# A change to a kernel

A Trainium2 kernel in Tile. Each change is traced through the code before it is run; then its result is given, and at the end why.

## The inputs

From the reference program:

~~~python
D_MODEL = 1024
BATCH = 1
SEQ = 256
DEPTH = 2
N_META = 16
BLOCK = 128
PAD = BLOCK - N_META
ROPE_THETA = 10000.0
NORM_EPS = 1e-6
MASK_VALUE = -1e30
MLA_HEADS = 8
MLA_Q_LORA = 256
MLA_KV_LORA = 128
MLA_NOPE = 64
MLA_ROPE = 32
MLA_V = 64
MLA_QK = MLA_NOPE + MLA_ROPE
SB_HEADS = 8
SB_HEAD_DIM = 64
DIFF_HEADS = 4
DIFF_HEAD_DIM = 64
DIFF_V_DIM = 2 * DIFF_HEAD_DIM
N_BRANCHES = 3
MLA_OUT = MLA_HEADS * MLA_V
SB_OUT = SB_HEADS * SB_HEAD_DIM
DIFF_QK = DIFF_HEADS * 2 * DIFF_HEAD_DIM
DIFF_OUT = DIFF_HEADS * DIFF_V_DIM
BRANCH_WIDTH = MLA_OUT + SB_OUT + DIFF_OUT
D_FF = 4 * D_MODEL
IN_SIZES = (MLA_Q_LORA, MLA_KV_LORA, MLA_ROPE,
            SB_OUT, SB_OUT, SB_OUT,
            DIFF_QK, DIFF_QK, DIFF_OUT,
            N_BRANCHES * D_MODEL)
IN_COLS = sum(IN_SIZES)
MOBA_HEAD_DIM = 128
MOBA_HEADS = D_MODEL // (2 * MOBA_HEAD_DIM)
MOBA_BLOCK = 256
MOBA_TOPK = 3
MOBA_QBLOCK = 32
GLA_DV = 128
GLA_HEADS = D_MODEL // (2 * GLA_DV)
GLA_DK = GLA_DV // 2
def setup_inputs(seed=0):
    out = dict(first_inputs(seed))
    for name, value in second_inputs(seed + 1).items():
        if name != "x":
            out[name + "_2"] = value
    return out
def setup_inputs(seed=0):
    import zlib
    import numpy as np
    out = dict(_drawn_inputs(seed))
    spreads = {}
    factors = {'mla_cq_norm_g': 8.0,
     'mla_ckv_norm_g': 6.136,
     'mla_q_norm_g': 8.0,
     'mla_k_norm_g': 7.693,
     'diff_q_norm_g': 3.447,
     'diff_k_norm_g': 3.57,
     'diff_out_norm_g': 3.11,
     'gate_b': 6.011,
     'rpe_bias_2': 10.772,
     'ev_gk_b_2': 8.0,
     'ev_norm_2': 27.923,
     'od_a_log_2': 3.989,
     'od_norm_2': 34.313}
    for name, (base, spread) in spreads.items():
        noise = np.random.default_rng([zlib.crc32(name.encode()), seed]).standard_normal(out[name].shape)
        drawn = base * np.exp(spread * noise) if base else spread * noise
        out[name] = __import__('jax').numpy.asarray(drawn.astype(out[name].dtype))
    for name, factor in factors.items():
        out[name] = (out[name] * factor).astype(out[name].dtype)
    return out
~~~

## The kernel

This version passes the check below. Parts that the changes do not touch are left out, as marked.

~~~python
import math
from contextlib import ExitStack
from itertools import chain, cycle
import numpy as np
import concourse.bass as bass
import concourse.tile as tile
from concourse import mybir
F32 = mybir.dt.float32
F32R = mybir.dt.float32r
BF16 = mybir.dt.bfloat16
I32 = mybir.dt.int32
AF = mybir.ActivationFunctionType
ALU = mybir.AluOpType
AX = mybir.AxisListType
PSUM = bass.MemoryType.PSUM
MUL, ADD, SUB, MAX = ALU.mult, ALU.add, ALU.subtract, ALU.max
LNEXP, EXPTANH, SILU = "natural_log_exp_and_others", "exp_and_others", "silu_and_others"
TABLED = (AF.Exp, AF.Ln, AF.Tanh, AF.Silu)
D = 1024
KD = 8
T = 272
S = 256
NM = 16
NEG = -1e30
EPS = 1e-6
ALPHA = float(4 ** 0.25)
NX = 28
NF = 4
# ... lines 29 to 34 stand in the diff
    k, m = w.shape
    return w.reshape(k // 128, 128, m // 128, 128).transpose(2, 1, 0, 3)
def colvec(v):
    return v.reshape(-1, 128).T
def constants():
    f = np.float32
    eye = np.eye(128, dtype=f)
    c = {}
    c["ident"] = eye
    k, j = np.meshgrid(np.arange(128), np.arange(128), indexing="ij")
    c["nsuf"] = np.where(k >= j, f(-1), f(0))
    c["nones"] = np.full((128, 128), -1, f)
    c["ones"] = np.ones((128, 128), f)
    c["mcaus"] = np.where(j <= k, f(0), f(NEG))
    c["mstrT"] = np.where(k < j, f(0), f(NEG))
    r64 = np.zeros((128, 128), f)
    for b in range(2):
        for i in range(32):
            r64[b * 64 + 32 + i, b * 64 + i] = -1
            r64[b * 64 + i, b * 64 + 32 + i] = 1
    c["r64"] = r64
    r32 = np.zeros((128, 128), f)
    for b in range(4):
        for i in range(16):
            r32[b * 32 + 16 + i, b * 32 + i] = -1
            r32[b * 32 + i, b * 32 + 16 + i] = 1
    c["r32"] = r32
    pos = np.concatenate([np.arange(144, 272), np.arange(16, 144), np.arange(16)]).astype(f)
    for d, nm in ((32, "32"), (64, "64")):
        half = d // 2
        inv = np.exp(f(-math.log(10000.0)) * (f(2.0) * np.arange(half, dtype=f) / f(d))).astype(f)
# ... lines 66 to 79 left out
    on = np.zeros((128, 240), f)
# ... lines 81 to 88 left out
    sq = np.zeros((128, 10, 8), f)
    for p in range(128):
        for ch in range(4):
            sq[p, ch, 2 * ch + p // 64] = 1
            sq[p, 6 + ch, 2 * ch + p // 64] = 1
        for ch in range(2):
            sq[p, 4 + ch, 4 * ch + p // 32] = 1
    c["selq"] = sq.reshape(128, 80)
# ... lines 97 to 107 left out
def constants2():
# ... lines 109 to 111 left out
    c["ident"] = np.eye(128, dtype=f)
    c["ones"] = np.ones((128, 128), f)
    same = k // 64 == j // 64
# ... lines 115 to 126 left out
    c["iotax"] = np.tile(np.arange(NX, dtype=f), (128, 1))
    c["offx"] = np.tile(64 * (np.arange(NX, dtype=f) + 1), (128, 1))
# ... lines 129 to 139 left out
    same = k // 64 == j // 64
# ... lines 141 to 151 left out
def constants_odd():
# ... lines 153 to 161 left out
    half = np.zeros((128, 128), f)
    half[0:8, :64] = 1
    half[32:40, 64:] = 1
    c["half"] = half
    return c
def masks2():
# ... lines 168 to 170 left out
    c["ident"] = np.eye(128, dtype=f)
# ... lines 172 to 185 left out
SMALL2 = [("ada_b", 96), ("lmg", 16), ("lmb", 16), ("lfg", 16), ("lfb", 16), ("gkb", 2), ("evn", 1),
          ("conv", 96), ("odn", 1), ("alog", 1), ("dtb", 1), ("rb", 128), ("rpe", 4), ("gkw", 256)]
def layout2(f, o):
# ... lines 189 to 194 left out
    d = {
        "ada_b": t2(f["ada_b_2"]), "lmg": t2(f["ln_mix_g_2"]), "lmb": t2(f["ln_mix_b_2"]),
        "lfg": t2(f["ln_ffn_g_2"]), "lfb": t2(f["ln_ffn_b_2"]),
# ... lines 198 to 220 left out
    o["router"] = f["moe_router_w_2"].reshape(2, 8, 128, 64).transpose(0, 2, 1, 3)
# ... lines 222 to 229 left out
def prep(i):
# ... lines 231 to 255 left out
    sm = []
    for l in range(2):
# ... lines 258 to 261 left out
        sm += [colvec(f["ln1_g"][l]), colvec(f["mla_cq_norm_g"][l]), colvec(f["mla_ckv_norm_g"][l]),
# ... lines 263 to 266 left out
    o["small"] = np.concatenate(sm, 1)
# ... lines 268 to 273 left out
SM_W = sum(n for _, n in SM_NAMES)
class Prog:
    def __init__(self, tc, ap, dbg=None):
        self.tc, self.nc, self.ap, self.dbg = tc, tc.nc, ap, dbg or {}
        self.cur_set, self.in_set, self.ln, self.affs = None, [], None, 0
# ... lines 279 to 285 left out
    def act(self, out, src, func, **k):
        i = self.nc.scalar.activation(out, src, func, **k).ins
        if func in TABLED and not self.tc.in_control_flow:
            if self.cur_set:
                self.after(i, self.cur_set)
            self.in_set.append(i)
# ... lines 292 to 294 left out
    def act_set(self, name):
        p = self.nc.scalar.preload_act_table_set(name).ins
        for i in self.in_set or ([self.cur_set] if self.cur_set else []):
            self.after(p, i)
        self.cur_set, self.in_set = p, []
# ... lines 300 to 307 left out
        lo = self.p_whl.tile([128, 1024], F32R, name="wlo")
        self.split(hi[:, :n], lo[:, :n], raw[:, :n])
        return hi, lo
    def lin(self, ps, w, xh, xl, nk, first=True, last=True, k0=0):
        hi, lo = w
        for k in range(k0, nk):
            c = slice(k * 128, (k + 1) * 128)
            self.mm(ps, hi[:, c], xh(k), first and k == k0, False)
            self.mm(ps, hi[:, c], xl(k), False, False)
        for k in range(k0, nk):
            self.mm(ps, lo[:, k * 128:(k + 1) * 128], xh(k), False, last and k == nk - 1)
    def rsq(self, out, ps, scale, newton=False, eps=EPS):
        nc = self.nc
        n = [ps.shape[0], ps.shape[1]]
        if not newton:
            self.act(out, ps, AF.Ln, scale=scale, bias=self.eps[:n[0]])
            self.act(out, out, AF.Exp, scale=-0.5)
            return
        v = self.p_tmp.tile([128, T], F32, name="rs_v", tag="t")[:n[0], :n[1]]
        if isinstance(eps, float):
            nc.vector.tensor_scalar(v, ps, scale, eps, op0=MUL, op1=ADD)
        else:
            nc.vector.scalar_tensor_tensor(v, ps, scale, eps, op0=MUL, op1=ADD)
        self.rsqrt(out, v)
    def rsqrt(self, out, v):
        nc = self.nc
# ... lines 334 to 343 stand in the diff
            t = self.pool(ctx, "out", 1).tile([128, KD, S], F32, name="out")
            for k in range(KD):
                self.scaled_by(self.nc.vector, t[:, k], self.x[:, k], gb, k)
                if k % chunk == chunk - 1:
                    eng.dma_start(out=self.ap[name][:, k - chunk + 1:k + 1], in_=t[:, k - chunk + 1:k + 1])
    def dump(self, name):
        if name in self.dbg:
            self.store(name, 8, self.nc.gpsimd)
    def pool(self, ctx, name, bufs, **k):
        return ctx.enter_context(self.tc.tile_pool(name=name, bufs=bufs, reuse_waits="tile", **k))
    def load_consts(self, pool, name, table):
        off, w = pack(table)
        t = pool.tile([128, w], F32, name=name)
        self.nc.scalar.dma_start(out=t, in_=self.ap[name])
        return {n: t[:, o:o + w] for n, (o, w) in off.items()}
    def load_masks(self, pool, tmp, name, table):
        off, w = pack(table)
        raw = tmp.tile([128, 1024], F32, name="wraw")[:, :w]
        self.nc.scalar.dma_start(out=raw, in_=self.ap[name])
        t = pool.tile([128, w], BF16, name=name)
        self.nc.vector.tensor_copy(t, raw)
        return {n: t[:, o:o + w] for n, (o, w) in off.items()}
    def setup(self, ctx):
        nc, ap = self.nc, self.ap
        self.p_res = self.pool(ctx, "res", 1)
        self.eps = self.p_res.tile([128, 1], F32, name="eps")
# ... lines 370 to 378 left out
    def pools1(self, ctx):
        nc, ap = self.nc, self.ap
        P = lambda *a, **k: self.pool(ctx, *a, **k)
# ... lines 382 to 394 left out
        self.act_set(SILU)
        self.act(self.cb, self.cb, AF.Silu)
        self.act_set(LNEXP)
# ... lines 398 to 402 left out
        sm = self.p_c.tile([128, 2 * SM_W], F32, name="sm")
        nc.scalar.dma_start(out=sm, in_=ap["small"])
        self.c = self.load_consts(self.p_c, "cst", CONST)
        self.sm = []
        off = 0
        for l in range(2):
            d = {}
            for n, w in SM_NAMES:
                d[n] = sm[:, off:off + w]
                off += w
            self.sm.append(d)
        self.identb = self.p_c.tile([128, 128], BF16, name="identb")
        nc.vector.tensor_copy(self.identb, self.c["ident"])
# ... lines 416 to 418 left out
    def scaled(self, g, N):
# ... lines 420 to 427 left out
        for k in range(KD):
            sq = self.p_tmp3.tile([128, T], F32, name="sq")[:, :N]
            self.act(sq, self.xT[:, k, :N], AF.Square)
            self.mm(ss, self.c["ones"], sq, k == 0, k == KD - 1)
# ... lines 432 to 434 left out
    def transpose_v(self, src, heads, dv, groups):
        nc = self.nc
        v = self.p_v.tile([128, 2, 512], F32, name="v")
        for t in range(2):
            ps = self.ps_s.tile([128, 512], F32, name="s")
            for c in range(4):
                nc.tensor.transpose(ps[:, c * 128:(c + 1) * 128], src[:, c, t * 128:(t + 1) * 128], self.c["ident"])
# ... lines 442 to 446 left out
        for c in range(4):
            g = c * groups // 4
            nc.tensor.transpose(ps[:n, c * 128:(c + 1) * 128], z[:, c, g * n:(g + 1) * n], self.c["ident"])
# ... lines 450 to 460 left out
    def block1(self, l):
        nc, c, sm = self.nc, self.c, self.sm[l]
        ap = self.ap
        last = l == 1
        N = S if last else T
        one, tmp, tmp3 = self.p_one, self.p_tmp, self.p_tmp3
        hh, hl, ms = self.scaled(sm["ln1"], T)
# ... lines 468 to 484 left out
        def small_norm(raw, ps_list, g, n, dim):
            ss = self.ps_s.tile([128, 512], F32, name="s")[:, :n]
            m = len(ps_list)
            for j, ps in enumerate(ps_list):
                nc.vector.tensor_copy(raw[:, j, :n], ps)
                sq = tmp3.tile([128, T], F32, name="sq")[:, :n]
                self.act(sq, ps, AF.Square)
                self.mm(ss, c["ones"], sq, j == 0, j == m - 1)
# ... lines 493 to 500 left out
        small_norm(cq, [proj("cq", 0, N), proj("cq", 1, N)], sm["cqg"], N, 256)
# ... lines 502 to 505 left out
        small_norm(ckv, [proj("ckv", 0, T)], sm["ckvg"], T, 128)
        self.split(ckh, ckl, ckv)
        tiles = [(0, 128), (128, 128)] + ([] if last else [(256, 16)])
        class Sums:
            def __init__(q, bank, sel0, row, scaled):
                q.row = slice(row, row + 8)
                q.k = bank[q.row, :T]
                q.q = bank[:, 400 + 24 * (row > 0):424 + 24 * (row > 0)]
# ... lines 514 to 516 left out
            def key(q, ps, j, rows=128):
                sq = tmp3.tile([128, T], F32, name="sq")
                self.act(sq[:rows], ps[:rows], AF.Square)
                self.mm(q.k, c["selk"][:rows, j * 8:(j + 1) * 8], sq[:rows], False, False)
            def query(q, ps, j):
                sq = tmp3.tile([128, T], F32, name="sq")[:, :N]
                self.act(sq, ps, AF.Square)
                w = c["selq"][:, (q.sel0 + j) * 8:(q.sel0 + j + 1) * 8]
                for ti, (t0, tn) in enumerate(tiles):
                    self.mm(q.q[:tn, ti * 8:ti * 8 + 8], sq[:, t0:t0 + tn], w, False, False)
# ... lines 527 to 538 left out
            def keys(q, dim):
                rk = tmp.tile([40, T], F32, name="rk", tag="t")[q.row]
                self.rsq(rk, q.k, 1.0 / dim, newton=True, eps=q.eps[1])
                def spread(h, n):
                    ps = self.ps_s.tile([128, 512], F32, name="s")[:, :T]
                    w = 128 // n
                    for i in range(n):
                        self.mm(ps[w * i:w * i + w], c["ident"][q.row, q.row.start + h + i:q.row.start + h + i + 1].to_broadcast([8, w]), rk)
# ... lines 547 to 561 left out
        bank = self.ps_q.tile([128, 512], F32, name="k")
        nc.vector.memset(bank[:40, :T], 0.0)
        nc.vector.memset(bank[:, 400:448], 0.0)
        sa = Sums(bank, 0, 0, False)
        sd = Sums(bank, 6, 32, True)
# ... lines 567 to 569 left out
        nc.vector.tensor_scalar(t, t, sm["krg"], None, op0=MUL)
        rope(krr, t, 32, T)
        dq = self.p_qk.tile([128, 4, T], F32, name="dq", tag="q")
        for j in range(4):
# ... lines 574 to 576 left out
            nc.vector.tensor_scalar(t, ps, sm["dqg"], None, op0=MUL)
# ... lines 578 to 581 left out
        for j in range(8):
            ps = self.ps_mm.tile([128, 512], F32, name="mm")[:, :T]
            self.lin(ps, (wu[0][:, j * 128:], wu[1][:, j * 128:]), lambda k: ckh[:, 0], lambda k: ckl[:, 0], 1)
            if j < 4:
                sa.key(ps, j)
                self.act(kn[:, j], ps, AF.Copy, scale=sm["kng"])
# ... lines 588 to 592 left out
        for j in range(6):
# ... lines 594 to 598 left out
            if j < 4:
                for i in range(2):
                    p = slice(64 * i, 64 * i + 64)
                    self.act(qa[:64, 2 * j + i, :N], ps[p], AF.Copy, scale=sm["qng"][p])
            else:
                t = tmp3.tile([128, T], F32, name="pre", tag="f")[:, :N]
                self.act(t, ps, AF.Copy, scale=sm["qrg"])
# ... lines 606 to 621 left out
        def softmax(rq, g, score):
            P, sums = {}, {}
            for ti, (t0, tn) in enumerate(tiles):
                rs4 = rq[:tn, ti, 4 * g:4 * g + 4]
                mx = tmp.tile([128, 4], F32, name="mx")[:tn]
                sums[ti] = s4 = tmp.tile([128, 4], F32, name="sm%d" % ti)[:tn]
# ... lines 628 to 652 left out
        def pv(P, v, g, hg, dv):
# ... lines 654 to 656 left out
            x0 = self.p_P.tile([128, 4, 256], F32, name="pt0")
            xm = self.p_P.tile([64, T], F32, name="ptm")
            ident = c["ident"]
            ps = self.ps_a.tile([128, 512], F32, name="a")
            for j in range(hg):
                nc.tensor.transpose(ps[:, j * 128:(j + 1) * 128], P[0][:, j, 0:128], ident)
            nc.vector.tensor_copy(x1[:, :hg].rearrange("p a b -> p (a b)"), ps[:, :hg * 128])
            for i in range(hg // 2):
                ps = self.ps_a.tile([128, 512], F32, name="a")
                for j in range(4):
                    nc.tensor.transpose(ps[:, j * 128:(j + 1) * 128], P[j % 2][:, i * 2 + j // 2, 128:256], ident)
                self.act(x0[:, i * 2:i * 2 + 2].rearrange("p a b -> p (a b)"), ps, AF.Copy)
            ps = self.ps_a.tile([128, 512], F32, name="a")[:, :T]
            for ti, (t0, tn) in enumerate(tiles):
# ... lines 671 to 673 left out
                nc.tensor.transpose(ps[:hm, t0:t0 + tn], m, ident[:tn, :tn])
            nc.vector.tensor_copy(xm[:hm, :N], ps[:hm, :N])
            for ch in range(2 * g, 2 * g + 2):
                o = self.ps_a.tile([128, 512], F32, name="a")[:, :N]
                for h in range(hg * g, hg * g + hg):
# ... lines 679 to 683 left out
                    self.mm(o[r:r + dv, 0:256], vt[:, 1, cs], x0[:, h - hg * g], False, False)
                    self.mm(o[r:r + dv, 0:128], vt[:, 0, cs], x1[:, h - hg * g], False, True)
                yield ch, o
        def attn_mla():
            def score(ps, h, t0, tn, k0, kn_, start, stop):
                self.mm(ps, qa[:, h, t0:t0 + tn], ka[:, h, k0:k0 + kn_], start, stop)
            for g in range(2):
# ... lines 691 to 695 left out
                if not last:
# ... lines 697 to 699 left out
        def attn_diff():
            def score(ps, m, t0, tn, k0, kn_, start, stop):
                self.mm(ps, dq[:, m // 2, t0:t0 + tn], self.kpad[:, m, k0:k0 + kn_], start, stop)
            for g in range(2):
# ... lines 704 to 715 left out
                for ch, o in pv(P, v_c, g, 2, 128):
                    s2 = tmp3.tile([128, T], F32, name="sq")[:, :N]
                    self.act(s2, o, AF.Square)
# ... lines 719 to 727 left out
        nc.vector.tensor_scalar(ngb, sm["gb"], -1.0, None, op0=MUL)
        acc = one.tile([128, KD, T], F32, name="acc", tag="qa")
# ... lines 730 to 740 left out
        def merge(b):
            g1 = gate(b, 0)
            for m in range(8):
# ... lines 744 to 749 left out
                dst = g if b else acc[:, m, :N]
                nc.vector.tensor_tensor(dst, g, ps, op=MUL)
                if b:
                    nc.gpsimd.tensor_tensor(acc[:, m, :N], acc[:, m, :N], g, op=ADD)
        dk = self.p_P.tile([128, 4, T], F32, name="dk", tag="dk")
        for j in range(4):
# ... lines 756 to 758 left out
            self.act(t, ps, AF.Copy, scale=sm["dkg"])
# ... lines 760 to 773 left out
        for j in range(2):
            nc.vector.tensor_tensor(pr[:, j:j + 1], sm["lam"][:64, 2 * j:2 * j + 1], sm["lam"][:64, 2 * j + 1:2 * j + 2], op=MUL)
# ... lines 776 to 783 left out
        nc.vector.tensor_scalar(dog, sm["dog"], 1.0 - lam_init, None, op0=MUL)
        attn_diff()
        sq = self.p_qk.tile([128, 4, T], F32, name="sbq", tag="q")
        for j in range(4):
            nc.vector.scalar_tensor_tensor(sq[:, j, :N], proj("sbq", j, N), 0.125, rs[:, :N], op0=MUL, op1=MUL)
# ... lines 789 to 805 left out
        for j in range(4):
            self.mm(zm, kbd[:, j], sq[:, j, :N], j == 0, j == 3 and last)
        if not last:
# ... lines 809 to 819 left out
        for h in range(8):
            j = h // 2
            z = self.ps_a.tile([128, 512], F32, name="a")[:, :384]
            self.mm(z[:, 0:128], sk[:, h, 0:128], sq[:, j, 0:128], True, False)
            self.mm(z[:, 0:128], self.identb, self.mb["mstrT"], False, False)
            self.mm(z[:, 128:384], sk[:, h, 128:256], sq[:, j, 0:256], False, False)
# ... lines 826 to 850 left out
        for m in range(8):
            self.act(mh[:, m, :N], acc[:, m, :N], AF.Copy, scale=-1.0)
            nc.vector.scalar_tensor_tensor(ml[:, m, :N], acc[:, m, :N], -1.0, mh[:, m, :N].bitcast(F32), op0=MUL, op1=SUB)
# ... lines 854 to 858 left out
        hh, hl, ms = self.scaled(sm["ln2"], N)
# ... lines 860 to 897 left out
    def pools2(self, ctx, nw, name, table):
        P = lambda *a, **k: self.pool(ctx, *a, **k)
# ... lines 900 to 906 left out
        consts = self.load_consts(self.p_one, name, table)
# ... lines 908 to 918 left out
            else:
                v.tensor_copy(g, mul)
            if add is None:
                v.memset(b, 0.0)
            else:
                v.tensor_copy(b, add)
            return g, b
        for o, i in zip((g, b), self.ln):
            if isinstance(mul, float):
                v.tensor_scalar(o, i, mul, None, op0=MUL)
            else:
                v.tensor_tensor(o, i, mul, op=MUL)
        if add is not None:
            v.tensor_tensor(b, b, add, op=ADD)
        return g, b
    def scaled_by(self, eng, out, src, gb, k):
        eng.tensor_scalar(out, src, gb[0][:, k:k + 1], gb[1][:, k:k + 1], op0=MUL, op1=ADD)
    def router(self, l):
        nc, m = self.nc, self.modT[l]
        self.gb2 = self.affine(m[:, 32:40], m[:, 24:32])
        rw = self.rw[:, l]
        ra = self.p_one.tile([128, KD, 64], F32, name="rwa", tag=self.cst)
        nc.vector.tensor_tensor(ra, rw, self.gb2[0][:, :, None].to_broadcast([128, KD, 64]), op=MUL)
        ps = self.ps_s.tile([128, 512], F32, name="s")[:, :64]
        for k in range(KD):
            self.mm(ps, self.gb2[1][:, k:k + 1].to_broadcast([128, 128]), rw[:, k], k == 0, k == KD - 1)
# ... lines 945 to 951 stand in the diff
            self.mm(ps, ones, t[:, k], k == 0, k == KD - 1)
# ... lines 953 to 962 stand in the diff
        if router:
            lg = bank()
            for j in range(2):
                for k in range(KD):
                    self.mm(lg[:, j * 64:j * 64 + 64], t[:, k, toks[j]], router[0][:, k], k == 0, k == KD - 1)
        self.rsq(rs, ss, 1.0 / D, newton=True, eps=1e-5)
        if router:
            for j in range(2):
                self.mm(lg[:, 128 + j:129 + j], rs[0:1, toks[j]], ones[0:1, 0:1])
            rc = self.p_c2.tile([128, 2], F32, name="rc")
            nc.vector.tensor_copy(rc, lg[:, 128:130])
            self.lg = self.p_c2.tile([128, 2, 64], F32, name="lg")
            for j in range(2):
                nc.vector.scalar_tensor_tensor(self.lg[:, j], lg[:, j * 64:j * 64 + 64], rc[:, j:j + 1], router[1],
                                               op0=MUL, op1=ADD)
        for k in range(0, KD, 2):
            nc.vector.tensor_tensor(self.x[:, k:k + 2], t[:, k:k + 2], rs[:, None, :].to_broadcast([128, 2, S]), op=MUL)
        self.ln = (g, b)
    def halves(self):
        a, b = slice(0, 128), slice(128, 256)
        return ((a, b), (b, a)) if self.rot else ((slice(0, S), slice(0, S)),)
    def mixer_in(self, l):
        nc = self.nc
        hh = self.p_one.tile([128, KD, S], F32R, name="hh", tag="hh")
        hl = self.p_one.tile([128, KD, S], F32R, name="hl", tag="hl")
        gb = self.affine(self.modT[l][:, 8:16], self.modT[l][:, 0:8])
# ... lines 989 to 999 left out
    def mixer_out(self, l, w, oh, ol):
# ... lines 1001 to 1009 left out
        router = self.router(l)
        head = []
        for m in range(2):
            wt = self.wload(w[m].rearrange("p k c -> p (k c)"), 1024)
            ps = self.ps_mm.tile([128, 512], F32, name="mm")[:, :S]
            self.lin(ps, wt, lambda k: oh[:, k], lambda k: ol[:, k], 4, last=False)
            head.append((ps, wt))
# ... lines 1017 to 1024 left out
        self.layer_norm(t, g, b, lambda: self.ps_s.tile([128, 512], F32, name="s")[:, :S], router=router)
    def gated_norm(self, o, w, gate, oh, ol):
        nc = self.nc
        sq = self.p_tmp3.tile([128, T], F32, name="sq")[:, :S]
        self.act(sq, o, AF.Square)
        ss = self.ps_s.tile([128, 512], F32, name="s")[:, :S]
        self.mm(ss, self.c2["ones"], sq)
        rs = self.p_tmp.tile([128, T], F32, name="gnr", tag="t")[:, :S]
        self.rsq(rs, ss, 1.0 / 128)
        of = self.p_tmp3.tile([128, T], F32, name="of", tag="f")[:, :S]
        nc.vector.scalar_tensor_tensor(of, o, w, rs, op0=MUL, op1=MUL)
        nc.vector.tensor_tensor(of, of, gate, op=MUL)
        self.split(oh, ol, of)
    def mixer_even(self, l):
        nc, ap, c, sm = self.nc, self.ap, self.c2, self.sm2
        with ExitStack() as ctx:
            ce = self.pools2(ctx, 3, "cste", CONSTE)
            P = lambda *a, **k: self.pool(ctx, *a, **k)
# ... lines 1043 to 1048 left out
            ident = c["ident"]
            ps = A()[:4, :384]
            self.mm(ps, sm["rpe"][:32], ce["rpeoh"][:32])
# ... lines 1052 to 1063 left out
            self.act_set(SILU)
            for j in range(4):
                self.act(silu[:, j], proj(W[20 + j]), AF.Silu)
            self.act_set(LNEXP)
# ... lines 1068 to 1078 left out
            def values(base):
# ... lines 1080 to 1083 left out
                for t in range(2):
                    ps = A()
                    for j in range(4):
                        nc.tensor.transpose(ps[:, j * 128:(j + 1) * 128], vT[:, j, t * 128:(t + 1) * 128], ident)
# ... lines 1088 to 1091 left out
            for j in range(2):
                self.mm(ps[:, j * S:(j + 1) * S], sm["gkw"][:16, j * 128:(j + 1) * 128], glr)
            u = one.tile([128, 2, S], F32, name="u")
            for j in range(2):
                self.act(u[:, j], ps[:, j * S:(j + 1) * S], AF.Identity, bias=sm["gkb"][:, j:j + 1])
# ... lines 1097 to 1103 left out
            for t in range(2):
                for j in range(2):
                    nc.tensor.transpose(ps[:, t * S + j * 128:t * S + (j + 1) * 128], u[:, j, t * 128:(t + 1) * 128], ident)
# ... lines 1107 to 1128 left out
            for t in range(2):
                for j in range(2):
                    nc.tensor.transpose(ps[:, t * S + j * 128:t * S + (j + 1) * 128], gk[:, j, t * 128:(t + 1) * 128], ident)
# ... lines 1132 to 1134 left out
            for t in range(2):
# ... lines 1136 to 1142 left out
                at.append(a)
# ... lines 1144 to 1160 left out
            for h in range(4):
# ... lines 1162 to 1166 left out
                self.gated_norm(o, sm["evn"], silu[:, h], oh[:, 4 + h], ol[:, 4 + h])
# ... lines 1168 to 1172 left out
            for h in range(4):
# ... lines 1174 to 1189 left out
                nc.tensor.transpose(ps[:, 0:128], Pt[0], ident)
                nc.tensor.transpose(ps[:, 128:256], Pt[1][:, 0:128], ident)
                nc.tensor.transpose(ps[:, 256:384], Pt[1][:, 128:256], ident)
# ... lines 1193 to 1200 left out
    def mixer_odd(self, l):
        nc, ap, c, sm, mb = self.nc, self.ap, self.c2, self.sm2, self.mb2
        v = nc.vector
        with ExitStack() as ctx:
            co = self.pools2(ctx, 3, "csto", CONSTO)
            P = lambda *a, **k: self.pool(ctx, *a, **k)
# ... lines 1207 to 1214 left out
            ident = c["ident"]
# ... lines 1216 to 1222 left out
            self.act(br[32:40], ps[32:40], AF.Identity, bias=sm["dtb"][32:40])
# ... lines 1224 to 1227 left out
            self.act(ea[32:40], sm["alog"][32:40], AF.Exp)
# ... lines 1229 to 1232 left out
            self.act_set(EXPTANH)
            lb, gn, gc, ek, beta, bge = (til(n, [128, 2, 8]) for n in ("lb", "gn", "gc", "ek", "beta", "bge"))
            ps = A()[:, :32]
            for t in range(2):
                nc.tensor.transpose(ps[:, t * 8:t * 8 + 8], lr[:8, toks(t)], ident[:8, :8])
                nc.tensor.transpose(ps[:, 16 + t * 8:24 + t * 8], gl[:, toks(t)], ident[:8, :8])
# ... lines 1239 to 1256 left out
            for t in range(2):
                nc.tensor.transpose(rows[:, toks(t)], gc[:, t], ident)
            gcr = one.tile([8, S], F32, name="gcr", tag="br")
            v.tensor_copy(gcr, rows)
            R = [til("R%d" % t, [128, 8, 64]) for t in range(2)]
            for t in range(2):
                nc.gpsimd.memset(R[t], 0.0)
                for i in range(2):
                    B8 = [8, 8, 64]
                    v.scalar_tensor_tensor(R[t][32 * i:32 * i + 8], rows[:, None, t * 128 + 64 * i:t * 128 + 64 * i + 64].to_broadcast(B8),
                                           -1.0, ident[:8, :8, None].to_broadcast(B8), op0=MUL, op1=MUL)
            identr = til("identr", [128, 16], F32R)
            v.tensor_copy(identr, ident[:, :16])
# ... lines 1270 to 1283 left out
            def inverse(t):
# ... lines 1285 to 1287 left out
                self.mm(ps, co["half"], f2(R[t]))
# ... lines 1289 to 1332 left out
            def conv(j):
# ... lines 1334 to 1338 left out
                w = sm["conv"][:, 4 * j:4 * j + 4]
# ... lines 1340 to 1343 left out
            def silu2(dst, a):
                th = tmp3.tile([128, T], F32, name="th", tag="sq")[:, :S]
                self.act(th, a, AF.Tanh, scale=0.5)
                v.scalar_tensor_tensor(dst, th, 1.0, a, op0=ADD, op1=MUL)
            def square(ss, x, h):
                sq = tmp3.tile([128, T], F32, name="sq")[:, :S]
                self.act(sq, x, AF.Square)
                self.mm(ss, c["selrow"][:, 15 - h:23 - h], sq, h == 0, h == 7)
# ... lines 1352 to 1360 left out
            self.act_set(LNEXP)
            unit(ss)
            self.act_set(EXPTANH)
# ... lines 1364 to 1366 left out
            def filler():
# ... lines 1368 to 1371 left out
                self.act_set(LNEXP)
                unit(ssq)
                self.act_set(EXPTANH)
# ... lines 1375 to 1409 left out
            for t in range(2):
                for g in range(2):
# ... lines 1412 to 1414 left out
                    for j in range(4):
                        nc.tensor.transpose(ps[:, j * 128:(j + 1) * 128], kT[:, 4 * g + j, toks(t)], ident)
# ... lines 1417 to 1421 left out
                    for j in range(4):
                        nc.tensor.transpose(ps[:, j * 128:(j + 1) * 128], vT[:, 4 * g + j, toks(t)], ident)
# ... lines 1424 to 1441 left out
            v.tensor_scalar(hodn, sm["odn"], 0.5, None, op0=MUL)
            def norm(t, g):
                gs = slice(4 * g, 4 * g + 4)
                o = oT[:, gs, toks(t)]
                sq = p_i.tile([128, 4, 128], F32, name="gsq", tag="iC")
                self.act(sq, o, AF.Square)
                ps = A()
                self.mm(ps, c["ones"], f2(sq))
# ... lines 1450 to 1501 left out
            for t in range(2):
                ch = [(i, *rows(2 * t + i)[1:], slice(t * 128 + 64 * i, t * 128 + 64 * i + 64)) for i in range(2)]
                for g, hs4 in quad:
# ... lines 1505 to 1526 left out
                    elif t and g == 0:
                        self.act_set(LNEXP)
# ... lines 1529 to 1534 left out
    def moe(self, l):
        nc, ap, c, sm = self.nc, self.ap, self.c2, self.sm2
        ident, m = c["ident"], self.modT[l]
        with ExitStack() as ctx:
            P = lambda *a, **k: self.pool(ctx, *a, **k)
            one, p_d, p_h, p_x, p_o, p_r = P("mone", 1), P("dd", 2), P("hh", 2), P("xg", 2), P("acc", 1), P("rt", 1)
# ... lines 1541 to 1547 left out
            bank = lambda: ps_y.tile([128, 512], F32, name="y")
            self.act_set(SILU)
            shared = self.eload([ap["sh"][l]], (0, 1))[0]
            ahead = [self.eload([ap["moe"][l, j] for j in range(2)])]
            shared += self.eload([ap["sh"][l]], (2,))[0]
            ahead += [self.eload([ap["moe"][l, e + j] for j in range(2)]) for e in range(2, NF, 2)]
            acc = p_o.tile([128, KD, S], F32, name="acc")
            hNh = one.tile([128, 2, D], F32R, name="hNh")
            hNl = one.tile([128, 2, D], F32R, name="hNl")
            h2 = p_x.tile([128, KD, S], F32, name="xg")
# ... lines 1558 to 1563 left out
            R = {}
            route = self.route(l, self.lg, p_r, A, R)
            next(route)
            for t in range(2):
                for g in range(2):
                    ps = bank()
                    for j in range(4):
                        nc.tensor.transpose(ps[:, j * 128:(j + 1) * 128], h2[:, 4 * g + j, t * 128:(t + 1) * 128], ident)
                    cs = slice(g * 512, (g + 1) * 512)
                    self.split(hNh[:, t, cs], hNl[:, t, cs], ps)
            gb = self.affine(ALPHA)
            for k in range(KD):
                self.scaled_by(nc.gpsimd, acc[:, k], self.x[:, k], gb, k)
            self.g2 = m[:, 40:48]
            s = []
            def up(j):
                u = ps_u.tile([128, 512], F32, name="u")
                for i in range(2):
                    o = i * 256 + j * 128
                    for k in range(KD):
                        self.mm(u[:, i * S:(i + 1) * S], shared[k // 4][:, k % 4 * 512 + o:k % 4 * 512 + o + 128], h2[:, k],
                                k == 0, k == KD - 1)
                s.append(p_h.tile([128, S], F32, name="sd%d" % j, bufs=1))
                self.act(s[j], u[:, 0:S], AF.Silu)
                nc.vector.tensor_tensor(s[j], s[j], u[:, S:2 * S], op=MUL)
            up(0)
            def down(half):
                for q in (2 * half, 2 * half + 1):
                    o = A()
                    for i in range(2):
                        cs = (2 * q + i) * 128
                        for k in range(2):
                            self.mm(o[:, i * S:(i + 1) * S], shared[2][:, k * 1024 + cs:k * 1024 + cs + 128], s[k], k == 0, k == 1)
                    self.combine(acc, q, o)
# ... lines 1598 to 1604 stand in the diff
            self.nc.vector.scalar_tensor_tensor(acc[:, k], o[:, i * S:(i + 1) * S], self.g2[:, k:k + 1], acc[:, k],
                                                op0=MUL, op1=ADD)
    def eload(self, srcs, parts=(0, 1, 2)):
        ws = [[] for _ in srcs]
        for i in parts:
            for w, src in zip(ws, srcs):
                t = self.p_ew.tile([128, 2048], F32, name="ew", tag="ew%d" % next(self.slots))
                self.last_load = self.nc.sync.dma_start(out=t, in_=src[:, 2048 * i:2048 * i + 2048]).ins
                w.append(t)
        return ws
    def route(self, l, lg, p, A, R):
        nc, c, sm, mb = self.nc, self.c2, self.sm2, self.mb2
        v = nc.vector
        ident = c["ident"]
        til = lambda name, shape, dt=F32: p.tile(shape, dt, name=name)
        sc, sel = til("sc", [128, 2, 64]), til("sel", [128, 2, 64])
        f2 = lambda a: a.rearrange("p a b -> p (a b)")
        self.act(f2(sc), f2(lg), AF.Tanh, scale=0.5)
        v.tensor_scalar(f2(sc), f2(sc), 0.5, 0.5, op0=MUL, op1=ADD)
        v.tensor_tensor(sel, sc, sm["rb"][:, 64 * l:64 * l + 64][:, None, :].to_broadcast([128, 2, 64]), op=ADD)
        m8 = til("m8", [128, 2, 8, 8])
        for t in range(2):
            for g in range(8):
                v.max(out=m8[:, t, g], in_=sel[:, t, 8 * g:8 * g + 8])
        gs, gm = til("gs", [128, 2, 8]), til("gm", [128, 2, 8])
        v.tensor_tensor(gs, m8[:, :, :, 0], m8[:, :, :, 1], op=ADD)
# ... lines 1631 to 1651 left out
        ws = til("ws", [128, 2])
        v.tensor_reduce(ws, W, AX.X, ADD)
        v.tensor_scalar(ws, ws, 1e-20, None, op0=ADD)
        v.reciprocal(ws, ws)
        for t in range(2):
            v.tensor_scalar(W[:, t], W[:, t], ws[:, t:t + 1], 2.5, op0=MUL, op1=MUL)
# ... lines 1658 to 1666 left out
        for t in range(2):
            ts = slice(t * 128, (t + 1) * 128)
            nc.tensor.transpose(ps[:, ts], pp[:, t], ident)
            nc.tensor.transpose(pw[:, ts], W[:, t], ident)
# ... lines 1671 to 1674 left out
        R.update(pp=pp, ppb=ppb, WT=WT)
# ... lines 1676 to 1696 left out
        R.update(pps=pps, Rm=Rm, Rb=Rb, ids=ids)
# ... lines 1698 to 1710 left out
        st, en, Sx = til("st", [64, 1]), til("en", [64, 1]), til("Sx", [64, NX])
        v.tensor_copy(st, ps[:, 0:1])
        v.tensor_tensor(en, st, n, op=ADD)
        v.tensor_scalar(Sx, c["iotax"][:64], st, None, op0=ALU.is_ge)
        v.scalar_tensor_tensor(Sx, c["iotax"][:64], en, Sx, op0=ALU.is_lt, op1=MUL)
        v.scalar_tensor_tensor(st, st, 64.0, big, op0=MUL, op1=SUB)
        po = til("po", [64, S])
        v.tensor_scalar(po, ppT, st, None, op0=ADD)
        ps = A()[:, :2 * NX]
        for t in range(2):
            self.mm(ps[:, t * NX:(t + 1) * NX], po[:, t * 128:(t + 1) * 128], Sx)
        ppx = til("ppx", [128, 2, NX])
        v.tensor_tensor(ppx, ps.rearrange("p (a b) -> p a b", a=2), c["offx"][:, None, :].to_broadcast([128, 2, NX]), op=SUB)
        ps = A()
        self.mm(ps[:NX, 0:S], Sx, po)
        self.mm(ps[:NX, S:2 * S], Sx, WT)
        ppxT, WTx = til("ppxT", [NX, S]), til("WTx", [NX, S])
        v.tensor_scalar(ppxT, ps[:NX, 0:S], c["offxp"][:NX], None, op0=SUB)
        v.tensor_copy(WTx, ps[:NX, S:2 * S])
        ps = A()[:1, :32]
        self.mm(ps[:, 0:NX], c["ecol"][:64, 0:1], Sx)
        self.mm(ps[:, NX:NX + 1], c["ecol"][:64, 1:2], n)
        idx = til("idx", [1, 32], I32)
        v.tensor_copy(idx[:, :NX + 1], ps[:, :NX + 1])
        R.update(ppx=ppx, ppxT=ppxT, WTx=WTx, idx=idx)
        yield
    def experts(self, l, R, route, acc, hNh, hNl, ahead, pools, up, down):
        nc, ap, c = self.nc, self.ap, self.c2
        ident = c["ident"]
# ... lines 1740 to 1746 stand in the diff
        def gather(col, cap):
            n = col.shape[2]
            w = n * cap
            Dm = p_d.tile([128, 2, 256], F32R, name="D")[:, :, :w].rearrange("p t (n s) -> p t n s", n=n)
            B = [128, 2, n, cap]
            nc.vector.tensor_tensor(Dm, c["iota1"][:, None, None, :cap].to_broadcast(B), col[:, :, :, None].to_broadcast(B),
                                    op=ALU.is_equal)
            xg = p_x.tile([128, KD, 256], F32, name="xg")
            for g in range(4):
                ps = ps_c.tile([128, 512], F32, name="o")
                for i in range(2):
                    k = 2 * g + i
                    for t in range(2):
                        for part in (hNh, hNl):
                            self.mm(ps[:, i * w:(i + 1) * w], part[:, t, k * 128:(k + 1) * 128],
                                    Dm[:, t].rearrange("p a b -> p (a b)"), t == 0 and part is hNh, t == 1 and part is hNl)
                dst = xg[:, 2 * g:2 * g + 2, :w]
                src = ps[:, :2 * w].rearrange("p (a b) -> p a b", a=2)
                if g % 2:
                    nc.vector.tensor_copy(dst, src)
                else:
                    self.act(dst, src, AF.Copy)
            return xg
        def block(xg, x0, ws, sel, places, weights, last=None):
            n = len(ws)
            m = 128 // n
            bc = ps_b.tile([128, 512], F32, name="b")
            for j, (sp, sw) in enumerate(sel):
                o = slice(m * j, m * j + m)
                B = [sp.shape[0], m]
                self.mm(bc[o, 0:S], sp.to_broadcast(B), places)
                self.mm(bc[o, S:2 * S], sw.to_broadcast(B), weights)
            C = p_h.tile([128, S], F32R, name="C")
            nc.vector.tensor_scalar(C, bc[:, 0:S], c["iotap%d" % n], None, op0=ALU.is_equal)
            wj = p_h.tile([128, S], F32, name="wj")
            rw = p_h.tile([128, 1], F32, name="rw")
            nc.vector.scalar_tensor_tensor(wj, C.bitcast(F32), 1.0, bc[:, S:2 * S], op0=MUL, op1=MUL, accum_out=rw)
            u = ps_u.tile([128, 512], F32, name="u")
            for k in range(KD):
                for j in range(n):
                    self.mm(u[m * j:m * j + m], xg[:, k, x0 + m * j:x0 + m * j + m],
                            ws[j][k // 4][:, (k % 4) * 512:(k % 4 + 1) * 512], k == 0, k == KD - 1)
# ... lines 1789 to 1791 left out
            if last:
                last(0)
            tp = ps_b.tile([128, 512], F32, name="b")[:, :256]
            for k in range(2):
                nc.tensor.transpose(tp[:, k * 128:(k + 1) * 128], s[:, k * 128:(k + 1) * 128], ident)
            hT = p_h.tile([128, 2, 128], F32, name="hT")
            self.act(hT.rearrange("p a b -> p (a b)"), tp, AF.Copy)
            if last:
                last(1)
            yy = []
            for q in range(2):
                yh = p_y.tile([128, 512], F32R, name="yh%d" % q)
                yl = p_y.tile([128, 512], F32R, name="yl%d" % q)
                yy.append((yh, yl))
                y = ps_y.tile([128, 512], F32, name="y")
                for k in range(2):
                    for j in range(n):
                        o = k * 1024 + q * 512
                        self.mm(y[m * j:m * j + m], hT[:, k, m * j:m * j + m], ws[j][2][:, o:o + 512], k == 0, k == 1)
                self.split(yh, yl, y)
            def finish(half):
                for q in (2 * half, 2 * half + 1):
                    o = ps_c.tile([128, 512], F32, name="o")
                    yh, yl = yy[half]
                    for i in range(2):
                        cs = slice((2 * q + i) % 4 * 128, ((2 * q + i) % 4 + 1) * 128)
                        self.mm(o[:, i * S:(i + 1) * S], yh[:, cs], C, True, False)
                        self.mm(o[:, i * S:(i + 1) * S], yl[:, cs], C, False, True)
                    self.combine(acc, q, o)
            return finish
        b, p, q = NF, NF + NB, NF + NB + NP
        two = [[(r, r + 1), (r + 2, r + 3)] for r in range(p, q, 4)]
        four = [[tuple(range(r, r + 4)), tuple(range(r + 4, r + 8))] for r in range(q, 64, 8)]
        groups = [[(r, r + 1), (r + 2, r + 3)] for r in range(0, NF, 4)]
        groups += [four[0], [(b,), (b + 1,)], four[1], [(b + 2,), (b + 3,)], four[2], two[0], two[1], four[3], two[2], four[4], two[3]]
# ... lines 1827 to 1832 stand in the diff
                ws = ahead.pop(0) if ahead else self.eload([dynamic(R["ids"], r) for r in u])
                if n in (0, 4):
                    next(route)
                def between(half, i=i, j=j, n=n, end=last):
                    if end:
                        end(half)
                    if n == 0 and half == 0:
                        up(1)
                    if n == 2:
                        down(half)
                    if half and j and i + 1 < len(groups):
# ... lines 1844 to 1862 stand in the diff
            self.setup(ctx)
            self.xT = self.p_res.tile([128, KD, T], F32, name="xT")
            self.x = self.xT[:, :, :S]
            ph = self.dbg.get("phases", "1aemom")
            self.rot = "1" in ph
            if "1" in ph:
                with ExitStack() as c1:
                    self.pools1(c1)
                    for l in range(2):
                        self.block1(l)
            else:
                nc.sync.dma_start(out=self.x, in_=ap["xin"])
            with ExitStack() as c2:
                self.p_c2 = self.pool(c2, "c2", 1)
                self.c2 = self.load_consts(self.p_c2, "cst2", CONST2)
                with ExitStack() as c3:
                    self.mb2 = self.load_masks(self.p_c2, self.pool(c3, "mtmp", 1), "masks2", MASKS2)
                self.identb2 = self.mb2["ident"]
                self.rw = self.p_c2.tile([128, 2, KD, 64], F32, name="rw")
                for l in range(2):
                    nc.scalar.dma_start(out=self.rw[:, l], in_=ap["router"][l])
                if "e" in ph:
                    self.mixer_even(0)
                    self.dump("dbg_mix0")
                if "m" in ph:
                    self.moe(0)
# ... lines 1889 to 1908 left out
~~~

## The check

Each version is built for the chip and then run in the instruction-level simulator with its race detector on. The run must end, and the outputs must be finite and agree with the reference within bounds. A version can fail by a data race, a semaphore race, a deadlock, NaN or inf, wrong values, a read of memory that it has not written, or a refusal by the build. The simulator fills memory that was never written with NaN and refuses most reads of bytes that still belong to an earlier tile. Tile gives a tile its slot at its first write; tiles of one tag take their slots in the order in which the code first writes them, while other ready work may be reordered; a deadlock over slots is found when the kernel is built.

## Change 1, to the kernel above

~~~diff
--- before.py
+++ after.py
@@ -29,6 +29,7 @@
 NW = 14
 NB = 4
 NP = 16
+MORE = 6
 def _cols(a):
     return np.ascontiguousarray(a)
 def tchunks(w):
@@ -334,10 +335,9 @@
         y = self.p_tmp.tile([128, T], F32, name="rs_y", tag="t")[:v.shape[0], :v.shape[1]]
         self.act(y, v, AF.Ln)
         self.act(y, y, AF.Exp, scale=-0.5)
-        nc.vector.tensor_tensor(v, v, y, op=MUL)
-        nc.vector.tensor_tensor(v, v, y, op=MUL)
-        nc.vector.tensor_scalar(v, v, -0.5, 1.5, op0=MUL, op1=ADD)
-        nc.vector.tensor_tensor(out, y, v, op=MUL)
+        self.act(out, y, AF.Square)
+        nc.vector.scalar_tensor_tensor(v, v, -0.5, out, op0=MUL, op1=MUL)
+        nc.vector.scalar_tensor_tensor(out, v, 1.5, y, op0=ADD, op1=MUL)
     def store(self, name, chunk, eng):
         gb = self.affine(1.0)
         with ExitStack() as ctx:
@@ -945,7 +945,7 @@
         rb = self.p_c2.tile([128, 64], F32, name="rbias")
         nc.vector.tensor_copy(rb, ps)
         return ra, rb
-    def layer_norm(self, t, g, b, bank, table=False, router=None):
+    def layer_norm(self, t, g, b, bank, router=None):
         nc, ones = self.nc, self.c2["ones"]
         ps, ss = bank(), bank()
         for k in range(KD):
@@ -953,10 +953,7 @@
         for k in range(KD):
             nc.vector.scalar_tensor_tensor(t[:, k], ps, -1.0 / D, t[:, k], op0=MUL, op1=ADD)
             sq = self.p_tmp3.tile([128, T], F32, name="sq")[:, :S]
-            i = nc.scalar.activation(sq, t[:, k], AF.Square).ins
-            if table and k == 0:
-                self.in_set.append(i)
-                self.act_set(LNEXP)
+            self.act(sq, t[:, k], AF.Square)
             self.mm(ss, ones, sq, k == 0, k == KD - 1)
         rs = self.p_tmp.tile([128, T], F32, name="lnr", tag="t")[:, :S]
         toks = [slice(0, 128), slice(128, 256)]
@@ -1598,7 +1595,8 @@
             self.experts(l, R, route, acc, hNh, hNl, ahead, (p_x, p_d, p_h, p_y, ps_u, ps_b, ps_y, ps_c), up, down)
             cy.close()
             self.p_tmp, self.p_tmp3 = P("tmp", 3), P("tmp3", 3)
-            self.layer_norm(acc, sm["lfg"][:, 8 * l:8 * l + 8], sm["lfb"][:, 8 * l:8 * l + 8], lambda: bank()[:, :S], True)
+            self.act_set(LNEXP)
+            self.layer_norm(acc, sm["lfg"][:, 8 * l:8 * l + 8], sm["lfb"][:, 8 * l:8 * l + 8], lambda: bank()[:, :S])
     def combine(self, acc, q, o):
         for i in range(2):
             k = 2 * q + i
@@ -1740,7 +1738,7 @@
         p_x, p_d, p_h, p_y, ps_u, ps_b, ps_y, ps_c = pools
         def dynamic(ids, r):
             with ExitStack() as c1:
-                if not self.tc.in_control_flow:
+                if self.last_load and not self.tc.in_control_flow:
                     c1.enter_context(self.tc.issue_after(self.last_load))
                 e = nc.sync.value_load(ids[0:1, r:r + 1], min_val=0, max_val=63)
             return ap["moe"][l, bass.ds(e, 1)].rearrange("a p c -> p (a c)")
@@ -1827,6 +1825,15 @@
         first = (self.identb2[:64], ident[:64])
         pair = lambda a, i: [tuple(x[:, r:r + 1] for x in (first if r < NF else (R["Rb"], R["Rm"]))) for r in a[i]]
         gathered = lambda g: gather(R["pp" if g[0][0] < NF else "pps"][:, :, g[0][0]:g[-1][-1] + 1], 128 // len(g[0]))
+        def more(x0):
+            if x0 < NX:
+                with self.tc.If(total > x0):
+                    xg = gather(R["ppx"][:, :, x0:x0 + 2], 64)
+                    ws = self.eload([dynamic(R["idx"], x0 + j) for j in range(2)])
+                    end = block(xg, 0, ws, [(ident[:NX, x0 + j:x0 + j + 1],) * 2 for j in range(2)], R["ppxT"], R["WTx"])
+                    for half in range(2):
+                        end(half)
+                    more(x0 + 2)
         xs, last, n = [gathered(groups[0])], None, 0
         for i, g in enumerate(groups):
             for j, u in enumerate(g):
@@ -1844,19 +1851,15 @@
                         xs.append(gathered(groups[i + 1]))
                 last = block(xs[i], 128 * j, ws, pair(g, j), R["ppb"], R["WT"], between)
                 n += 1
+            if i == MORE:
+                for half in range(2):
+                    last(half)
+                last = None
+                total = nc.values_load(R["idx"][0:1, NX:NX + 1], min_val=0, max_val=NX)
+                more(0)
+                self.last_load = None
         for half in range(2):
             last(half)
-        def more(x0):
-            if x0 < NX:
-                with self.tc.If(total > x0):
-                    xg = gather(R["ppx"][:, :, x0:x0 + 2], 64)
-                    ws = self.eload([dynamic(R["idx"], x0 + j) for j in range(2)])
-                    end = block(xg, 0, ws, [(ident[:NX, x0 + j:x0 + j + 1],) * 2 for j in range(2)], R["ppxT"], R["WTx"])
-                    for half in range(2):
-                        end(half)
-                    more(x0 + 2)
-        total = nc.values_load(R["idx"][0:1, NX:NX + 1], min_val=0, max_val=NX)
-        more(0)
     def run(self):
         nc, ap = self.nc, self.ap
         with ExitStack() as ctx:
~~~

### Trace

1. The diff, hunk by hunk.
 - A new constant `MORE = 6`.
 - `rsqrt`: four VectorE operations become one ScalarE Square into `out` and two `scalar_tensor_tensor`. Buffers: `y`, `v` (tag "t") and the caller's `out`.
 - `layer_norm`: the `table` argument goes, and the Square goes through `self.act`.
 - `moe`: `self.act_set(LNEXP)` now precedes `layer_norm`.
 - `dynamic`: `issue_after` is skipped when `self.last_load` is falsy.
 - `experts`: `more` is defined earlier and runs after group 6 instead of at the end. It touches tags "xg", "D", "C", "wj", "rw", "hT", "yh*", "yl*", the "ew" slots, four PSUM pools and `R["idx"]`.

2. Arithmetic of `rsqrt`. Before, `v` became v·y·y, then -0.5·v+1.5, then `out` = y·v. Now `out` = y², `v` = (v·-0.5)·y², `out` = (v+1.5)·y. The values agree up to rounding. Square is a cheap function outside `TABLED`, and `layer_norm` already used it.

3. Does any caller pass `out` equal to `v`? Square would then destroy v. In `rsq`, `v` is a fresh tile and `out` is the caller's, so they differ. Direct callers of `rsqrt` are not among the printed lines. Where `out` aliases nothing, the chain y → out → v → out orders itself through the tracked dependences.

4. `out` is now also an input, so its partitions matter. `layer_norm` passes `rs`, a [128, 256] view, with `v` and `y` at 128 partitions: all start at 0, legal.

5. `Sums.keys` is the other printed Newton caller: `rk = tmp.tile([40, T], F32, name="rk", tag="t")[q.row]`, then `self.rsq(rk, q.k, 1.0 / dim, newton=True, eps=q.eps[1])`. Two objects are made: `sa = Sums(bank, 0, 0, False)` with row 0:8, and `sd = Sums(bank, 6, 32, True)` with row 32:40.
 - For `sa`: `out` starts at 0, `v` at 0, `y` at 0.
 - For `sd`: `ps` = `bank[32:40, :T]`, so n = [8, 272]. `v = self.p_tmp.tile([128, T], ...)[:n[0], :n[1]]` is partitions 0:8, and `y` likewise `[:v.shape[0]]` = 0:8. `out` is `rk` at 32:40.

6. The old operations for `sd`: `tensor_tensor(v, v, y)` has inputs at 0 and 0; the last, `tensor_tensor(out, y, v)`, has inputs at 0 and 0 with only its output at 32. The SBUF inputs always shared a start partition.

7. The new operations for `sd`: the Square reads `y` at 0 and writes at 32, with one input, so it closes. The second, `scalar_tensor_tensor(v, v, -0.5, out, ...)`, has SBUF tensor inputs `v` at partition 0 and `out` at partition 32. The third reads `v` and `y`, both at 0. So exactly the middle instruction mixes quadrants.

8. Is the mixed operand refused? The Trainium skill's VectorE page states that the compiler back end compares the start partitions of the SBUF inputs of `scalar_tensor_tensor` among others and refuses the instruction with NCC_IBIR297 when they differ. Tile adds waits for the related hang, which concerns ordering and does not make the operand acceptable to that verifier. The version is built for the chip. The exception for a pointer scalar in PSUM does not apply, since the scalar is -0.5.

9. Does `sd.keys` run? Its call falls in left-out lines. The body of `keys` is written for the row: `c["ident"][q.row, q.row.start + h + i:...]`, which needs `q.row.start` only because a non-zero row is used, and `q.k` is accumulated by `key`. The differential branch is normalised per head, so the call for row 32 is strongly indicated.

10. The `rsq` line `scalar_tensor_tensor(v, ps, scale, eps, ...)` has only `eps` possibly in SBUF, as `ps` is in PSUM; it is unchanged and has no such pair.

11. `MORE`. NF=4, NB=4, NP=16 give b=4, p=8, q=24. `groups` is one plus eleven, twelve entries; index 6 is `two[0]`. Is `idx` written by then? n is 0,1 in group 0, 2,3 in group 1, 4,5 in group 2. `next(route)` at n=4 is the third advance, counting the one in `moe`. The number of yields lies partly in left-out lines, but the passing code reads `idx` with no other advance printed, so all stages are done by n=4, before group 6.

12. Slots of "xg". In the block (6, j=1), `between(1)` already gathers group 7, so `xs[7]` is live when `more(0)` runs. `xs[6]` has no reader left after its block, so `more(0)` can take its slot. `more(2)` needs another: Tile allocates from a free pool, and the tile of `more(0)` is released after its block, while `xs[7]` keeps the other. One free slot suffices at every depth. After the branches group 8 takes that slot in the same way.

13. Pending `last`: both halves run before `more(0)` and `last = None`, so group 7's `between` sees `end` None. `last` after the loop is group 11's finish. No finish is lost or doubled. `C` and `yh`/`yl` of group 6 are therefore consumed before the branches.

14. `self.last_load`: inside a branch `eload` sets it to an instruction of the branch. `self.last_load = None` follows `more(0)`, so group 7's `dynamic` skips `issue_after`; its `eload` sets it anew. The second `moe` begins with `eload`. This closes. "ew" tags: each nested level takes 6 of the cycle, and all are read by their own block.

15. Table sets. Silu inside a branch is not in `in_set`, so could the LNEXP load move ahead of it? The Silus of groups 7 to 11 are issued after the branches and are in `in_set`; `act_set` adds an edge from each, so the load follows them. The Square needs no tracking. `rsq` Ln and Exp follow `cur_set`.

16. Weighing. The moved overflow path closes on the free slot of "xg" and on `self.last_load = None`. The shortened Newton step puts SBUF inputs at partitions 0 and 32 into one `scalar_tensor_tensor` for `sd`, in a build-time rule independent of schedule. The expected first failure is a refusal by the build; the residual doubt is the unprinted `sd.keys` call and whether the check's build runs that verifier.

Verdict before the run: the build refuses it (chance of passing: 26 in 100).

### Result

The version deadlocked.

~~~text
DeadlockException: Deadlock detected!
Tile xg_16724 (needed by I-16721, BassTileConditionalBlock from kernel.py::1830) is waiting for a slot of tag 'xg' (without tag= or offset=, a tile's tag is its name) of pool 'xg' (bufs=2); only 1 of that tag's slots is held (by xg_16620), but this control-flow block can't start until as many are free as its body uses.
If the tiles on a line above must be live at the same time, raise bufs= for their tag or give some of them another tag.
  line 1907, in kernel: with tile.TileContext(nc) as tc:
~~~

## Trying a fix

The message puts a conditional block of `more` at pool `xg`, `bufs=2`: `xg_16620` holds one slot, and the block cannot start until as many are free as its body uses. With only one held, the body must count two; the nested `more(x0 + 2)` supplies further `xg` tiles. In block (6, j=1), `between(1)` runs `xs.append(gathered(groups[i + 1]))`, so `xs[7]` is very likely `xg_16620`. Its readers are group 7's blocks, written after the branches and kept behind them by tag order (their `u` tiles follow those of the branches), so it cannot be released first. Step 12 wrongly let one slot serve every depth. Moving `more(0)` to `MORE` set this off: at the end no next gather existed. The repair must leave both slots free there, as long as each level writes an `xg` tile of its own under that tag; delaying that single gather keeps `bufs=2` and the move.

~~~diff
--- before.py
+++ after.py
@@ -1848,5 +1848,5 @@
                     if n == 2:
                         down(half)
-                    if half and j and i + 1 < len(groups):
+                    if half and j and i + 1 < len(groups) and i != MORE:
                         xs.append(gathered(groups[i + 1]))
                 last = block(xs[i], 128 * j, ws, pair(g, j), R["ppb"], R["WT"], between)
@@ -1859,4 +1859,5 @@
                 more(0)
                 self.last_load = None
+                xs.append(gathered(groups[i + 1]))
         for half in range(2):
             last(half)
~~~

Before the branches `xs[6]` has its last reader and `xs[7]` is not yet written, so both `xg` slots come free, as at the old place. The later append still makes `xs[7]` the eighth entry, and `D` gains a free slot too. No tile is added. The remaining risk is a hidden fault: the operands at partitions 0 and 32 in `rsqrt`, a cycle of the `ew` slots, or the table loads around the branches. Chance of passing: 77 in 100.

The patched version passed the check.

The pass bears out the slot count and `xs[7]` as the held tile, since the patch moves its gather alone; no chip ran the patched version. The patch cures the fault for the check and gives up group 7's early gather. "The repair must leave both slots free" holds for `bufs=2` as long as each level writes an `xg` tile of its own under that tag. The message also offers a larger `bufs`, but no run shows whether the body would still count only two slots of three. "`D` gains a free slot" is wrong: only `gather` itself reads `Dm`.

## Why change 1 failed

What decides is that this control-flow block can't start until as many `xg` slots are free as its body uses, as the build's message states. A tile whose readers are held behind the block, as here by tag order, cannot make room for it. Before the change, `more(0)` stood after the last group: no prefetched tile remained, so both slots could come free, and the fourteen nested levels shared them.

On a chip. The build stops while the instructions are being ordered, so no program exists and nothing reaches a chip.

The trace in hindsight. Step 12 went wrong. It found the right tag and the live `xs[7]`, then treated the nested levels as straight-line code whose tiles are released one by one. Tile schedules an `If` as a discrete unit, and `more(x0 + 2)` stands inside the `with self.tc.If(total > x0):` of its caller, so the outer block's demand takes in the deeper levels. Step 16 repeats the error where it says that the moved overflow path "closes on the free slot of "xg"".

Steps 8 and 16 forecast a build refusal over `scalar_tensor_tensor(v, v, -0.5, out, ...)` with inputs at partitions 0 and 32. The patched version keeps those lines and passed, so either this check's build does not apply that test or `keys` is never called for row 32, a call that step 9 could only infer. The pass does not settle which, nor what the compiler back end would answer.

To carry over. When a tile written before a control-flow block is still read after it, count for each tag the slots still held across the block against all slots its whole body uses, nested blocks included. Do not assume that a slot released inside the body lowers that demand.
